# A change to a kernel

A Trainium2 kernel in raw Bass. Each change is traced through the code before it is run; then its result is given, and at the end why.

## The inputs

From the reference program:

~~~python
D_MODEL = 2048
BATCH = 1
SEQ = 256
DEPTH = 1
HEAD_DIM = 64
A_Q_HEADS = 12
A_KV_HEADS = 4
A_GROUP = A_Q_HEADS // A_KV_HEADS
WINDOW = 128
BLOCK = 128
B_HEADS = 12
C_HEADS = 4
C_HEAD_DIM = 128
MEM_TOKENS = 256
N_BRANCHES = 3
A_WIDTH = A_Q_HEADS * HEAD_DIM
A_KV_WIDTH = A_KV_HEADS * HEAD_DIM
B_WIDTH = B_HEADS * HEAD_DIM
C_WIDTH = C_HEADS * C_HEAD_DIM
EPS = 1e-6
NEG = -1e30
IN_SIZES = (A_WIDTH, A_KV_WIDTH, A_KV_WIDTH, A_WIDTH,
            B_WIDTH, B_WIDTH, B_WIDTH, B_WIDTH, B_HEADS,
            C_WIDTH, C_WIDTH,
            N_BRANCHES * D_MODEL)
IN_WIDTH = sum(IN_SIZES)
IN_OFFSETS = tuple(int(o) for o in np.cumsum(IN_SIZES)[:-1])
N_MEM = 256
CONV_WIDTH = D_MODEL // 2
CONV_K = 3
HG_HEADS = 8
HG_KEY_DIM = 128
HG_VAL_DIM = D_MODEL // 2 // HG_HEADS
HG_FWIDTH = HG_HEADS * HG_KEY_DIM
HG_VWIDTH = HG_HEADS * HG_VAL_DIM
HG_CHUNK = 64
LOG_TINY = 1e-30
MEM_HEADS = 4
MEM_HEAD_DIM = D_MODEL // 2 // MEM_HEADS
BRANCH_WIDTH = D_MODEL // 2
def setup_inputs(seed=0):
    out = dict(first_inputs(seed))
    for name, value in second_inputs(seed + 1).items():
        if name != "x":
            out[name + "_2"] = value
    return out
def setup_inputs(seed=0):
    import zlib
    import numpy as np
    out = dict(_drawn_inputs(seed))
    spreads = {}
    factors = {'norm_gain': 6.48,
     'mem_norm_gain': 8.0,
     'q_gain_a': 8.0,
     'k_gain_a': 8.0,
     'sinks_a': 54.904,
     'q_gain_b': 8.0,
     'k_gain_b': 8.0,
     'q_gain_c': 8.0,
     'k_gain_c': 8.0,
     'hg_norm_w_2': 200.0,
     'norm_mix_post_2': 104.276,
     'norm_mem_2': 200.0,
     'norm_ffn_pre_2': 77.742,
     'norm_ffn_post_2': 165.503,
     'conv_ffn_b_2': 200.0,
     'conv_mix_w_2': 4.508,
     'norm_mix_pre_2': 8.0,
     'mem_2': 2.878,
     'w_mem_kv_2': 2.872}
    for name, (base, spread) in spreads.items():
        noise = np.random.default_rng([zlib.crc32(name.encode()), seed]).standard_normal(out[name].shape)
        drawn = base * np.exp(spread * noise) if base else spread * noise
        out[name] = __import__('jax').numpy.asarray(drawn.astype(out[name].dtype))
    for name, factor in factors.items():
        out[name] = (out[name] * factor).astype(out[name].dtype)
    return out
~~~

## The kernel

This version passes the check below. Parts that the changes do not touch are left out, as marked.

~~~python
from contextlib import ExitStack
import numpy as np
import concourse.bass as bass
from concourse import mybir
F32 = mybir.dt.float32
F32R = mybir.dt.float32r
U8 = mybir.dt.uint8
ALU = mybir.AluOpType
ACT = mybir.ActivationFunctionType
AX = mybir.AxisListType.X
P = 128
D = 2048
S = 256
T = S // P
KT = D // P
NB = 512
# ... lines 17 to 20 left out
HD = 64
AH, AKV, AG = 12, 4, 3
BH = 12
CH, CD = 4, 128
AW, AKW, BW, CW = AH * HD, AKV * HD, BH * HD, CH * CD
# ... lines 26 to 30 left out
BR = D // 2
HH, HK = 8, 128
MH, MD = 4, 256
FF = 5632
FT = FF // P
# ... lines 36 to 39 left out
V_CONV, V_HG = (0, 80), (0, 104)
# ... lines 41 to 46 left out
def shape_constants():
# ... lines 48 to 51 left out
    before = own + P
# ... lines 53 to 69 left out
    def after(self, engine, step, it=0):
        n = self.steps[engine]
        return self.sems[engine], it * len(n) + n.index(step) + 1
    def mark(self, engine, step):
        n = self.steps[engine]
        assert n[self.place[engine]] == step, (n[self.place[engine]], step)
        self.place[engine] = (self.place[engine] + 1) % len(n)
        return self.sems[engine], 1
# ... lines 78 to 87 left out
FULL = [2] * (KT // 2)
def plan():
    gate_a = FULL + [2, 2, 1, 1]
    gate_c = FULL + [1, 1, 1, 1]
# ... lines 92 to 102 left out
    phases, before = {}, None
    for name, times, sizes, blocks in spec:
        before = Phase(name, times, sizes, before)
        before.blocks = blocks
        phases[name] = before
# ... lines 108 to 114 left out
):
    phases, chunks = plan()
    ctx = ExitStack()
    def sem(name):
        return ctx.enter_context(nc.semaphore(name))
    base = (nc.sbuf_base + 31) // 32 * 32
    names = set()
    def at(name, offset, shape, dt=F32):
        assert name not in names
        names.add(name)
        return nc.alloc_sbuf_tensor_at(name, [P, *shape], dt, offset=base + offset)
    CHUNK = 2 * NB * 4
    TK = S * 4
    RAW_AT, HI_AT, LO_AT = 0, RING * CHUNK, 2 * RING * CHUNK
    X_AT = 3 * RING * CHUNK
    CONST_AT = X_AT + 2 * KT * TK
    O_AT = CONST_AT + 11776
    W_AT = O_AT + 48 * TK
# ... lines 133 to 137 left out
    oh = at("oh", O_AT, [24, S], F32R)
    ol = at("ol", O_AT + 24 * TK, [24, S], F32R)
# ... lines 140 to 162 left out
    rnx = const("rnx", [T])
# ... lines 164 to 176 left out
    pb = at("pb", W_AT + 16384, [T, 4 * BW])
    pc = at("pc", W_AT + 40960, [T, 2 * CW])
# ... lines 179 to 182 left out
    y1 = at("y1", W_AT, [T, D])
# ... lines 184 to 187 left out
    a_kt = at("a_kt", W_AT + 45056, [2, S])
# ... lines 189 to 192 left out
    a_kn = at("a_kn", W_AT + 55296, [T, AKW])
# ... lines 194 to 217 left out
    hg = at("hg", W_AT, [4, T, BR])
    cv = at("cv", W_AT + 32768, [3, T, BR])
    mq = at("mq", W_AT + 57344, [T, BR])
# ... lines 221 to 223 left out
    d_q = at("d_q", O_AT + 18 * TK, [T, MD])
    d_k = at("d_k", O_AT + 20 * TK, [T, MD])
    d_qt = at("d_qt", O_AT + 22 * TK, [2, S])
    d_kt = at("d_kt", O_AT + 40 * TK, [2, S])
    d_p = at("d_p", O_AT + 42 * TK, [T, S])
    d_pt = at("d_pt", O_AT + 44 * TK, [T, S])
    qt = at("qt", W_AT + 32768, [HH, S])
    zt = at("zt", W_AT + 40960, [HH, S])
    H_AT = W_AT + 49152
    h_a = at("h_a", H_AT, [S])
    h_l = at("h_l", H_AT + 1024, [S])
    h_pre = at("h_pre", H_AT + 2048, [S])
    h_suf = at("h_suf", H_AT + 3072, [S])
    h_k = at("h_k", H_AT + 4096, [S])
    h_e = at("h_e", H_AT + 5120, [S])
    h_g = at("h_g", H_AT + 6144, [S])
    h_sc = at("h_sc", H_AT + 8192, [T, P])
    h_off = at("h_off", H_AT + 9216, [P])
    h_o = at("h_o", H_AT + 9728, [T, HK])
    h_ls = at("h_ls", H_AT + 10752, [S])
    h_d = at("h_d", H_AT + 11776, [S])
    y2 = at("y2", W_AT, [T, D])
    mix = at("mix", W_AT, [T, D])
    x2 = at("x2", W_AT + 16384, [T, D])
    gpost = at("gpost", W_AT + 32768, [D])
    F_W = W_AT + 40960
    f_g = at("f_g", F_W, [T, NB])
    f_v = at("f_v", F_W + 4096, [T, NB])
# ... lines 252 to 257 left out
    tp = [ctx.enter_context(nc.psum_tensor(f"tp{n}", [P, NB], F32)) for n in range(2)]
    sc = [ctx.enter_context(nc.psum_tensor(f"sc{n}", [P, NB], F32)) for n in range(2)]
# ... lines 260 to 284 left out
    win_prep = Stage(sem, "win_prep", pe=["k"], act=["sq", "rt", "silu", "k"], dve=["ms", "e", "r", "kn"])
# ... lines 286 to 296 left out
    fg = Stage(
        sem, "fg",
# ... lines 299 to 301 left out
    ub_split = Stage(sem, "ub_split", **split_steps(3))
    me_prep = Stage(sem, "me_prep", act=["sq0", "sq1", "rt", "silu"], dve=["ms0", "ms1", "e", "r"])
    me = Stage(sem, "me", pe=["qk", "s", "pt", "o"], act=["q", "k", "p", "pt"], dve=["qn", "kn", "m", "rd", "on", "u"])
    uc_split = Stage(sem, "uc_split", **split_steps(2))
# ... lines 306 to 311 left out
    ma = Stage(sem, "ma", pe=["q", "k", "s", "pt", "o"], act=["sq", "sk", "q", "k", "p", "pt"], dve=["m", "rd", "u"])
    ym_split = Stage(sem, "ym_split", **split_steps(4))
    hg_prep = Stage(sem, "hg_prep", pe=[f"t{n}" for n in range(8)], act=[f"t{n}" for n in range(8)] + ["silu"])
# ... lines 315 to 323 left out
    hr = Stage(
        sem, "hr", pe=["d"] + [f"s{n}" for n in LV] + ["s7", "o"],
        act=[f"e{k}{n}" for n in range(8) for k in "lr"] + ["off", "sq0", "sq1", "rt"],
        dve=hr_dve + ["e", "r", "on", "u"])
    yb_split = Stage(sem, "yb_split", **split_steps(4))
# ... lines 329 to 382 left out
    def stationary(name, block):
# ... lines 384 to 388 left out
        if name.startswith("gate"):
            if block == 0:
                return xh, xl, own
            first = {"gate_a": 16, "gate_b": 0, "gate_c": 6, "gate_conv": 0, "gate_mem": 16, "gate_hg": 8}[name]
# ... lines 393 to 401 left out
    def run(engine, name, body, first=None, last=None):
        ph = phases[name]
        begin, end = 0, ph.times
        if first or ph.c0 == 0:
            (first or body)(ph, 0)
            begin = 1
        if last:
            end -= 1
        if end - begin == 1:
            body(ph, begin)
        elif end > begin:
            with engine.Fori(begin, end) as i:
                body(ph, i)
        if last:
            last(ph, end)
    def late(side):
        return lambda i, j: side(i, j - 1)
# ... lines 419 to 422 left out
    def end_phase(engine, name, wait=True):
        engine.drain().then_inc(phase_end, 1)
        if wait:
            engine.wait_ge(*ended(name))
# ... lines 427 to 430 left out
        def rows(dst, vec, n, landed=in_const):
# ... lines 432 to 511 left out
    def _(pe):
        def mm(o, lhsT, rhs, start=True, stop=True):
            return nc.tensor.matmul(o, lhsT, rhs, start=start, stop=stop)
        def tr(o, in_):
            k = in_.shape[0]
            return nc.tensor.transpose(o, in_, ident[0:k, :])
        def chunk(ph, i, j, pos):
            blk, k0, size, last = pos
            pair = blk % 2
# ... lines 521 to 535 left out
        def stream(side, ready=None):
            def body(ph, i):
                for j, pos in enumerate(positions(ph)):
                    if ready:
                        ready(i, j)
                    chunk(ph, i, j, pos)
                    side(i, j)
            return body
        nothing = lambda i, j: None
        def split(st, src, ready, n, kts=None):
            bank = tp[n % 2]
            if n >= 2:
                pe.wait_ge(*st.after("dve", f"l{n - 2}"))
            if ready:
                pe.wait_ge(*ready)
            for kk in range(2):
                for t in range(T):
                    ins = tr(bank[:, kk * S + t * P:kk * S + (t + 1) * P], src(t, (2 * n + kk) * P))
            ins.then_inc(*st.mark("pe", f"t{n}"))
        def norm_split(st, src, n):
            split(st, src, st.after("dve", "n1"), n)
        def stepwise(st, src, ready, side):
# ... lines 558 to 563 left out
            def have(i, j):
                if i == 0 and j < BANKS:
                    pe.wait_ge(*st.after("dve", f"l{j}"))
            return stream(ahead, have)
        pe.wait_ge(in_first, 16 * 2)
        nc.tensor.transpose(sc[0][:, 0:KT], vrow[0:KT, V_NORM[0]], ident[0:KT, 0:KT]).then_inc(*setup.mark("pe", "vn"))
        def vectors(i, j):
            if i == 1 and j == 0:
                pe.wait_ge(in_const, 16 * N_CONST)
                pe.wait_ge(*setup.after("dve", "vn"))
                for g in range(3):
# ... lines 575 to 589 stand in the diff
                        ins = tr(tp[0][:, pair * S + t * P:pair * S + (t + 1) * P], a_qn[:, t, 2 * pair:2 * pair + 2, :].rearrange("p h d -> p (h d)"))
                ins.then_inc(*win.mark("pe", "q"))
# ... lines 592 to 608 left out
            if 6 <= j < 10:
                g = j - 6
                pe.wait_ge(*win.after("act", "p", i))
                if g >= 2:
                    pe.wait_ge(*win.after("act", f"pt{g - 2}", i))
# ... lines 614 to 621 stand in the diff
                for t in range(T):
                    for k in range(KT):
# ... lines 624 to 638 left out
            if j == 15:
                pe.wait_ge(*fg_prep.after("dve", "c"))
                for t in range(T):
                    ins = tr(sc[1][0:BH, t * P:(t + 1) * P], cq[:, t])
                ins.then_inc(*fg_prep.mark("pe", "ct"))
# ... lines 644 to 650 stand in the diff
                for what, src, bank in (("q", b_qn, tp[0]), ("k", b_kn, tp[1])):
                    pe.wait_ge(*fg.after("dve", f"{what}n", i))
                    for n, w in pairs:
                        for t in range(T):
                            ins = tr(bank[0:w, n * S + t * P:n * S + (t + 1) * P], src[:, t].rearrange("p h d -> p (h d)")[:, n * P:n * P + w])
                    ins.then_inc(*fg.mark("pe", what))
            if j in (1, 2):
                for g in ((0, 1) if j == 1 else (2,)):
                    pe.wait_ge(*fg.after("act", "k", i))
# ... lines 660 to 665 left out
            if 7 <= j < 10:
# ... lines 667 to 672 left out
                mm(o, b_pt[:, g % 2, 2], v(1), start=False).then_inc(*fg.mark("pe", f"o{g}"))
            if 6 <= j < 9:
                g = j - 6
                pe.wait_ge(*fg.after("act", "p", i))
                if g >= 2:
                    pe.wait_ge(*fg.after("act", f"pt{g - 2}", i))
# ... lines 679 to 690 stand in the diff
                for n, src in enumerate((c_qn, c_kn)):
                    for t in range(T):
                        ins = tr(tp[0][:, n * S + t * P:n * S + (t + 1) * P], src[:, t])
                ins.then_inc(*me.mark("pe", "qk"))
            if j == 2:
                pe.wait_ge(*me.after("act", "k", i))
                for t in range(T):
                    ins = mm(sc[0][:, t * S:(t + 1) * S], c_qt[:, t * P:(t + 1) * P], c_kt[:])
                ins.then_inc(*me.mark("pe", "s"))
            if j == 5:
                pe.wait_ge(*me.after("act", "p", i))
# ... lines 702 to 704 left out
                ins.then_inc(*me.mark("pe", "pt"))
            if j == 7:
                pe.wait_ge(*me.after("act", "pt", i))
                for t in range(T):
                    for m in range(T):
# ... lines 710 to 736 stand in the diff
                pe.wait_ge(*conv.after("dve", "u", i))
                for what, src, bank in (("u", u_st, tp[0]), ("b", cb_st, tp[1])):
                    for n in range(2):
                        for t in range(T):
                            ins = tr(bank[:, n * S + t * P:n * S + (t + 1) * P], src[:, t, n])
                    ins.then_inc(*conv.mark("pe", what))
            if j == 5:
                pe.wait_ge(*conv.after("dve", "y", i))
                for what, src, bank in (("q", d_q, tp[0]), ("k", d_k, tp[1])):
                    pe.wait_ge(*ma.after("act", f"s{what}", i))
# ... lines 747 to 757 left out
            if j == 10:
                pe.wait_ge(*ma.after("act", "p", i))
# ... lines 760 to 762 left out
                ins.then_inc(*ma.mark("pe", "pt"))
            if j == 12:
                pe.wait_ge(*ma.after("act", "pt", i))
                for t in range(T):
                    for m in range(T):
                        ins = mm(sc[1][:, t * MD:(t + 1) * MD], d_pt[:, m, t * P:(t + 1) * P],
# ... lines 769 to 778 stand in the diff
            for h in range(2):
                for t in range(T):
# ... lines 781 to 787 stand in the diff
                if j == 0:
                    pe.wait_ge(*hp.after("dve", "k", it))
                    for t in range(T):
                        ins = mm(sc[0][:, t * P:(t + 1) * P], h_k[:, t * P:(t + 1) * P],
                                 qt[:, bass.ds(it, 1), t * P:(t + 1) * P].rearrange("p a b -> p (a b)"))
# ... lines 793 to 806 left out
                if j == 9:
                    pe.wait_ge(*hr.after("act", "off", it))
                    pe.wait_ge(*hr.after("dve", "mk6", it))
                    v = lambda t: hg[:, 2, t, bass.ds(it * HK, HK)]
                    mm(sc[1][:, 0:HK], h_sc[:, 0], v(0))
                    mm(sc[1][:, HK:2 * HK], h_off[:], v(0), stop=False)
# ... lines 813 to 825 stand in the diff
        def ffn(i, at_, step):
            st, n = ("g", f_g) if step < 2 else ("v", f_v)
# ... lines 828 to 839 left out
                ffn(i, j, j - 1)
        run(pe, "ffn_first", stepwise(x2_split, lambda t, c: x2[:, t, c:c + P], lambda n: post1.after("dve", f"x{n // 2}"), nothing))
# ... lines 842 to 848 stand in the diff
        def go(o, in_, func=ACT.Copy, **kw):
            return nc.scalar.activation(o, in_, func, **kw)
        def convert(c, slot, size, uses):
            act.wait_ge(loaded[slot], 16 * uses)
            if not (isinstance(c, int) and c < RING):
                act.wait_ge(chunk_done, c - (RING - 1))
            go(hi[:, slot, 0:size], raw[:, slot, 0:size]).then_inc(hi_ready, 1)
        def stream(side, skip_last=False):
            def body(ph, i):
                for j in range(ph.n):
                    c = ph.chunk(i, j + LEAD)
                    if not (skip_last and j + LEAD >= ph.n):
                        slot = (ph.c0 + j + LEAD) % RING
                        size = ph.sizes[j + LEAD] if j + LEAD < ph.n else 2
                        convert(c, slot, size, i * (ph.n // RING) + ((ph.c0 + j + LEAD) // RING + 1))
                    side(i, j)
            return body
        def evacuate(ph, i, blk, dst, scale=None):
# ... lines 867 to 874 left out
        def split_hi(st, dst, n, gain=None):
            act.wait_ge(*st.after("pe", f"t{n}"))
            for kk in range(2):
                k = 2 * n + kk
                kw = dict(func=ACT.Identity, scale=vcol[:, gain[0], gain[1] + k:gain[1] + k + 1]) if gain else {}
                ins = go(dst(k), tp[n % 2][:, kk * S:(kk + 1) * S], **kw)
            ins.then_inc(*st.mark("act", f"h{n}"))
# ... lines 882 to 886 left out
        def scales(st, src, bank, r):
            def side(i, j):
                if i == 0 and 3 <= j < 7:
                    for n in (2 * j - 6, 2 * j - 5):
                        square(st, src, bank, n)
                if i == 0 and j == 7:
                    act.wait_ge(*st.after("dve", "e"))
                    go(r[:], r[:], ACT.Sqrt).then_inc(*st.mark("act", "rt"))
                    act.wait_ge(*st.after("dve", "r"))
            return side
        def stepwise(st, dst, gain=None):
            for n in range(2):
                split_hi(st, dst, n, gain)
            def side(i, j):
                if i == 0 and j + 2 < BANKS:
                    split_hi(st, dst, j + 2, gain)
# ... lines 903 to 911 left out
        def into(dst, scale):
            def side(i, j):
                blk = ends(ph_of[0], j)
                if blk is not None:
# ... lines 916 to 922 stand in the diff
                if before:
                    before(i, j)
                both(i, j)
# ... lines 926 to 932 stand in the diff
            convert(c, c, 2, 1)
        def a_side(i, j):
# ... lines 935 to 938 left out
        go_phase("a_proj", a_side, lambda t, i, b: pa[:, t, bass.ds(i * 2 * NB + b * NB, NB)],
                 before=scales(x_norm, lambda t: x_in[:, t], sc[1], rnx), scale=lambda b: rnx)
        end_phase(act, "a_proj")
        go(a_sq[:], pa[:, :, 0:AW + AKW], ACT.Square).then_inc(*win_prep.mark("act", "sq"))
# ... lines 943 to 951 stand in the diff
            if j == 4:
                act.wait_ge(*win.after("dve", "neg", i))
# ... lines 954 to 961 left out
            if 6 <= j < 10:
                g = j - 6
                act.wait_ge(*win.after("pe", f"pt{g}", i))
# ... lines 965 to 971 stand in the diff
        def c_side(i, j):
            if j == 0:
# ... lines 974 to 987 left out
            if j == 12:
                act.wait_ge(*fg_prep.after("dve", "a"))
                go(tf[:], tf[:], ACT.Exp, scale=-1.0).then_inc(*fg_prep.mark("act", "e"))
                act.wait_ge(*fg_prep.after("act", "e"))
                go(tf[:], tf[:], ACT.Ln, bias=1.0).then_inc(*fg_prep.mark("act", "l"))
            if 18 <= j < 21:
# ... lines 994 to 999 stand in the diff
                ph = ph_of[0]
                if j == KT // 2 - 1:
                    act.wait_ge(chunk_done, ph.chunk(i, j) + 1)
                    act.wait_ge(sig_free, i * T + (1 + T * gates_before))
                    for t in range(T):
                        kw = dict(scale=rnx[:, t:t + 1]) if name in ("gate_a", "gate_b", "gate_c") else {}
                        go(sig[:, t], acc[0][t][:], ACT.Sigmoid, **kw).then_inc(acc_free[0], 1)
                if more:
                    more(i, j)
            return side
        def forget(i, j):
# ... lines 1011 to 1016 left out
            if j == 4:
# ... lines 1018 to 1023 left out
                ins.then_inc(*fg.mark("act", "p"))
            if 6 <= j < 9:
                g = j - 6
                act.wait_ge(*fg.after("pe", f"pt{g}", i))
                if g >= 2:
                    act.wait_ge(*fg.after("pe", f"o{g - 2}", i))
# ... lines 1030 to 1037 stand in the diff
            go(me_sq[:], src[:, :, 0:CW], ACT.Square).then_inc(*me_prep.mark("act", f"sq{n}"))
        head_root(me_prep, 2 * CH)
        z3 = pc[:, :, CW:2 * CW]
        go(z3, z3, ACT.Silu).then_inc(*me_prep.mark("act", "silu"))
        def memory(i, j):
            if j == 0:
                act.wait_ge(*me.after("pe", "qk", i))
                go(c_qt[:], tp[0][:, 0:S], ACT.Identity, scale=gqk[:, 2:3]).then_inc(*me.mark("act", "q"))
                go(c_kt[:], tp[0][:, S:2 * S]).then_inc(*me.mark("act", "k"))
            if j == 3:
                act.wait_ge(*me.after("dve", "m", i))
                for t in range(T):
                    ins = go(c_p[:, t], sc[0][:, t * S:(t + 1) * S], ACT.Exp, bias=nmax[:, t:t + 1], accum_out=den[:, t:t + 1])
                ins.then_inc(*me.mark("act", "p"))
# ... lines 1052 to 1062 stand in the diff
            y1_hi(i, j)
            if j == 4:
                act.wait_ge(in_mem2, 16)
# ... lines 1066 to 1081 left out
        def hg_side(i, j):
# ... lines 1083 to 1091 left out
            if j == 5:
                for what, dst, bank in (("q", d_qt, tp[0]), ("k", d_kt, tp[1])):
                    act.wait_ge(*ma.after("pe", what, i))
                    go(dst[:].rearrange("p a b -> p (a b)"), bank[:]).then_inc(*ma.mark("act", what))
            if j == 8:
                act.wait_ge(*ma.after("dve", "m", i))
                for t in range(T):
                    ins = go(d_p[:, t], sc[0][:, t * S:(t + 1) * S], ACT.Exp, bias=nmax[:, t:t + 1], accum_out=den[:, t:t + 1])
                ins.then_inc(*ma.mark("act", "p"))
            if j == 10:
                act.wait_ge(*ma.after("pe", "pt", i))
                go(d_pt[:].rearrange("p a b -> p (a b)"), tp[0][:]).then_inc(*ma.mark("act", "pt"))
# ... lines 1104 to 1111 stand in the diff
            go(dst, sc[n % 2][:], ACT.Silu if n < 4 else ACT.Copy).then_inc(*hg_prep.mark("act", f"t{n}"))
        go(hg[:, 3], hg[:, 3], ACT.Silu).then_inc(*hg_prep.mark("act", "silu"))
        end_phase(act, "hg_prep")
# ... lines 1115 to 1117 left out
        def gates_of(it, j):
            if j == 8:
                act.wait_ge(*hp.after("dve", "a", it))
                go(h_l[:], h_a[:], ACT.Exp, scale=-1.0).then_inc(*hp.mark("act", "e1"))
# ... lines 1122 to 1131 left out
        def recur(first):
            def side(i, j):
# ... lines 1134 to 1147 left out
                if j == 9:
                    act.wait_ge(*hr.after("pe", "o", it))
                    for t in range(T):
                        go(h_e[:, 0:HK], sc[1][:, t * HK:(t + 1) * HK], ACT.Square, accum_out=ssk[:, t:t + 1]).then_inc(*hr.mark("act", f"sq{t}"))
# ... lines 1152 to 1154 left out
                if not (isinstance(it, int) and it == HH - 1):
                    gates_of(it + 1, j)
            return side
        for j in range(8, 11):
# ... lines 1159 to 1169 stand in the diff
            def side(i, j):
                ph = ph_of[0]
                blk = ends(ph, j)
                if blk is None:
                    return
                act.wait_ge(chunk_done, ph.chunk(i, j) + 1)
                if i or blk:
                    last = (i, blk - 1) if blk else (i - 1, ph.blocks - 1)
                    act.wait_ge(acc_free[last[1] % 2], 2 * ph.use(*last) + T)
                for t in range(T):
                    col = i * 2 + blk
                    go(dst[:, t, bass.ds(col * NB, NB)], acc[blk % 2][t][:]).then_inc(*st.mark("act", f"m{col}{t}"))
                    if t:
                        act.wait_ge(acc_free[blk % 2], 2 * ph.use(i, blk) + t)
                    go(sc[0][:], acc[blk % 2][t][:], ACT.Square, accum_out=ss4[:, t, bass.ds(col, 1)]).then_inc(acc_free[blk % 2], 1)
# ... lines 1185 to 1195 left out
        def ffn_up(first, ph):
            def side(i, j):
                if not first:
                    x2_scales(i, j)
                    x2_hi(i, j)
                if first and j == 3:
                    ffn_act(i)
                if first and j == 6:
                    ffn_hi(i)
                if j == 7:
                    ffn_ev(i, 0, ph)
                if j == 15:
                    ffn_ev(i, 1, ph)
                    act.drain().then_inc(*ffs.mark("act", "ev"))
# ... lines 1210 to 1227 left out
        stream(k, skip_last=True)(ph, 1)
# ... lines 1229 to 1231 left out
    def _(dve):
# ... lines 1233 to 1237 left out
        def stream(side, skip_last=False):
            def body(ph, i):
                for j in range(ph.n):
                    if not (skip_last and j + LEAD >= ph.n):
                        size = ph.sizes[j + LEAD] if j + LEAD < ph.n else 2
                        convert(ph.chunk(i, j + LEAD), (ph.c0 + j + LEAD) % RING, size)
                    side(i, j)
            return body
        nothing = lambda i, j: None
        def split_lo(st, dst, hi_of, n, gain=None):
            dve.wait_ge(*st.after("act", f"h{n}"))
            for kk in range(2):
                k = 2 * n + kk
                src, h = tp[n % 2][:, kk * S:(kk + 1) * S], hi_of(k).bitcast(F32)
                if gain:
                    g = vcol[:, gain[0], gain[1] + k:gain[1] + k + 1]
                    ins = v.scalar_tensor_tensor(dst(k), src, g, h, ALU.mult, ALU.subtract)
                else:
                    ins = v.tensor_tensor(dst(k), src, h, ALU.subtract)
            ins.then_inc(*st.mark("dve", f"l{n}"))
# ... lines 1258 to 1271 left out
        def scales(st, r):
            def side(i, j):
                if i == 0 and j == 6:
                    dve.wait_ge(*st.after("act", f"sq{4 * T - 1}"))
                    v.tensor_reduce(r[:], ss4[:], AX, ALU.add).then_inc(*st.mark("dve", "ms"))
                    dve.wait_ge(*st.after("dve", "ms"))
                    v.tensor_scalar(r[:], r[:], 1.0 / D, EPS, ALU.mult, ALU.add).then_inc(*st.mark("dve", "e"))
                if i == 0 and j == 7:
                    dve.wait_ge(*st.after("act", "rt"))
                    v.reciprocal(r[:], r[:]).then_inc(*st.mark("dve", "r"))
            return side
        def stepwise(st, dst, hi_of, gain=None):
            for n in range(2):
                split_lo(st, dst, hi_of, n, gain)
            def side(i, j):
                if i == 0 and j + 2 < BANKS:
                    split_lo(st, dst, hi_of, j + 2, gain)
# ... lines 1289 to 1325 left out
        def window(i, j):
# ... lines 1327 to 1365 left out
        def c_side(i, j):
# ... lines 1367 to 1390 left out
                v.tensor_scalar(ct[0:BH], sc[1][0:BH, 0:S], -1.0, None, ALU.mult).then_inc(*fg_prep.mark("dve", "ct"))
            if 18 <= j < 21:
# ... lines 1393 to 1398 stand in the diff
                    more(i, j)
                if j != ph.n - 1:
                    return
                dve.wait_ge(acc_free[0], 2 * ph.use(i, 0) + T)
                dve.wait_ge(chunk_done, ph.chunk(i, j) + 1)
                for t in range(T):
                    v.tensor_tensor(sig[:, t], sig[:, t], acc[1][t][:], ALU.mult).then_inc(acc_free[1], 1)
                for t in range(T):
                    dve.wait_ge(acc_free[1], 2 * ph.use(i, 1) + t + 1)
                    col = y[:, t, bass.ds(i * NB, NB)]
                    if first:
                        v.tensor_copy(col, sig[:, t]).then_inc(sig_free, 1)
                    else:
                        v.tensor_tensor(col, col, sig[:, t], ALU.add).then_inc(sig_free, 1)
            return side
        def forget(i, j):
            if j == -1:
                for what, dst, col, h0 in (("qn", b_qn, 0, 0), ("kn", b_kn, BW, BH)):
                    src = pb[:, :, bass.ds(i * AG * HD + col, AG * HD)].rearrange("p t (h d) -> p t h d", d=HD)
# ... lines 1418 to 1439 left out
            if j == 5:
                dve.wait_ge(*fg.after("act", "p", i))
                v.reciprocal(rden[:, 0:6], den[:, 0:6]).then_inc(*fg.mark("dve", "rd"))
            if j == 10:
                dve.wait_ge(*fg.after("pe", "o2", i))
                dve.wait_ge(*fg.after("dve", "rd", i))
                o = sc[0][:].rearrange("p (t c) -> p t c", t=T)[:, :, 0:AG * HD].rearrange("p t (g d) -> p t g d", d=HD)
                r = rden[:, 0:6].rearrange("p (g t) -> p t g", t=T)
                v.tensor_tensor(b_o[:], o, over(r, [P, T, AG, HD]), ALU.mult).then_inc(*fg.mark("dve", "on"))
                dve.wait_ge(*fg.after("dve", "on", i))
                z = pb[:, :, bass.ds(i * AG * HD + 3 * BW, AG * HD)].rearrange("p t (h d) -> p t h d", d=HD)
# ... lines 1451 to 1458 stand in the diff
        dve.wait_ge(*me_prep.after("dve", "ms1"))
        root_mean(me_prep, ssh[:, :, 0:2 * CH], 2 * CH, CD)
        def memory(i, j):
            if j == -1:
                dve.wait_ge(*me_prep.after("dve", "r"))
                for what, dst, src, h0 in (("qn", c_qn, pc, 0), ("kn", c_kn, mk1, CH)):
                    r = ssh[:, :, bass.ds(i + h0, 1)].to_broadcast([P, T, CD])
                    v.tensor_tensor(dst[:], src[:, :, bass.ds(i * CD, CD)], r, ALU.mult).then_inc(*me.mark("dve", what))
            if j == 2:
                dve.wait_ge(*me.after("pe", "s", i))
                v.tensor_reduce(nmax[:, 0:T], sc[0][:].rearrange("p (t m) -> p t m", t=T), AX, ALU.max, negate=True).then_inc(*me.mark("dve", "m"))
            if j == 4:
                dve.wait_ge(*me.after("act", "p", i))
                v.reciprocal(rden[:, 0:T], den[:, 0:T]).then_inc(*me.mark("dve", "rd"))
            if j == 7:
                dve.wait_ge(*me.after("pe", "o", i))
                dve.wait_ge(*me.after("dve", "rd", i))
                o = sc[1][:, 0:T * CD].rearrange("p (t d) -> p t d", t=T)
                v.tensor_tensor(c_qn[:], o, over(rden[:, 0:T], [P, T, CD]), ALU.mult).then_inc(*me.mark("dve", "on"))
# ... lines 1478 to 1488 stand in the diff
            ph = phases["out"]
            y1_lo(i, j)
# ... lines 1491 to 1494 left out
            blk, _, _, last = positions(ph)[j]
# ... lines 1496 to 1515 left out
        def hg_side(i, j):
# ... lines 1517 to 1539 left out
            if j == 7:
                dve.wait_ge(*ma.after("pe", "s", i))
                v.tensor_reduce(nmax[:, 0:T], sc[0][:].rearrange("p (t m) -> p t m", t=T), AX, ALU.max, negate=True).then_inc(*ma.mark("dve", "m"))
            if j == 9:
                dve.wait_ge(*ma.after("act", "p", i))
                v.reciprocal(rden[:, 0:T], den[:, 0:T]).then_inc(*ma.mark("dve", "rd"))
            if j == 12:
                dve.wait_ge(*ma.after("pe", "o", i))
                dve.wait_ge(*ma.after("dve", "rd", i))
                v.tensor_tensor(mq[:, :, bass.ds(i * MD, MD)], sc[1][:].rearrange("p (t d) -> p t d", t=T),
# ... lines 1550 to 1557 stand in the diff
            return w[:, :, 0], w[:, :, 1]
        def gates_of(it, j):
            z = zt[:, bass.ds(it, 1)].rearrange("p a b -> p (a b)")
            if j == 8:
                v.scalar_tensor_tensor(h_a[:], z, -1.0, z, ALU.mult, ALU.max).then_inc(*hp.mark("dve", "a"))
            if j == 9:
                dve.wait_ge(*hp.after("act", "l1", it))
                v.scalar_tensor_tensor(h_ls[:], z, 0.0, h_l[:], ALU.min, ALU.subtract).then_inc(*hp.mark("dve", "ls"))
# ... lines 1566 to 1579 left out
        def recur(first):
            def side(i, j):
# ... lines 1582 to 1607 left out
                if j == 9:
# ... lines 1609 to 1614 left out
                    v.tensor_tensor(h_o[:], o, over(ssk[:, 0:T], [P, T, HK]), ALU.mult).then_inc(*hr.mark("dve", "on"))
                    dve.wait_ge(*hr.after("dve", "on", it))
                    u = hg[:, 3, :, bass.ds(it * HK, HK)]
                    v.tensor_tensor(u, h_o[:], u, ALU.mult).then_inc(*hr.mark("dve", "u"))
                if not (isinstance(it, int) and it == HH - 1):
                    gates_of(it + 1, j)
            return side
        for j in range(8, 12):
            gates_of(0, j)
# ... lines 1624 to 1635 stand in the diff
            dve.wait_ge(*kept.after("act", f"m{b}{T - 1}"))
            part = src[:, :, b * NB:(b + 1) * NB]
            v.tensor_tensor(part, part, gain[:, b * NB:(b + 1) * NB].unsqueeze(1).to_broadcast([P, T, NB]), ALU.mult).then_inc(*st.mark("dve", f"w{b}"))
        def post(st, ph, src, res):
# ... lines 1640 to 1695 left out
        last = FT // 4 - 1
# ... lines 1697 to 1707 left out
        stream(down_side, skip_last=True)(ph, 1)
# ... lines 1709 to 1727 left out
~~~

## The check

Each version is built for the chip and then run in the instruction-level simulator with its race detector on. The run must end, and the outputs must be finite and agree with the reference within bounds. A version can fail by a data race, a semaphore race, a deadlock, NaN or inf, wrong values, a read of memory that it has not written, or a refusal by the build. The simulator fills memory that was never written with NaN and refuses most reads of bytes that still belong to an earlier tile. The race detector takes semaphore waits and drains, with what follows from them, as order. Queue order serves between TensorE's matmuls and transposes, except in the row-tile case below; on another engine it does not order a compute instruction's write after an earlier compute instruction's read, whatever the distance. It also counts as data races, when nothing orders them, two engines on one PSUM bank and 32-partition quadrant, reads included; two matmuls from different row tiles of one tiling mode into one bank and quadrant; and two Pool instructions in which different Q7 cores both read or both write the same 16 partitions, the cores being counted from each operand's start partition. A wait on an engine's compute instruction covers its earlier compute instructions. Most reads of SBUF or PSUM bytes last written under another tensor's name are refused, padding included.

## Change 1, to the kernel above

~~~diff
--- before.py
+++ after.py
@@ -575,15 +575,17 @@
                     ins = nc.tensor.transpose(sc[0][:, g * P:g * P + V_ROWS[g]], vrow[0:V_ROWS[g], g], ident[0:V_ROWS[g], 0:V_ROWS[g]])
                 ins.then_inc(*setup.mark("pe", "v"))
         run(pe, "a_proj", stepwise(x_split, lambda t, c: x_in[:, t, c:c + P], lambda n: (in_x[n // 4], 16), vectors))
-        end_phase(pe, "a_proj")
-        pe.wait_ge(*win_prep.after("dve", "kn"))
-        for t in range(T):
-            for pair in range(2):
-                ins = tr(tp[0][:, pair * S + t * P:pair * S + (t + 1) * P], a_kn[:, t, pair * P:(pair + 1) * P])
-        ins.then_inc(*win_prep.mark("pe", "k"))
-        pe.wait_ge(*win_prep.after("act", "k"))
+        end_phase(pe, "a_proj", wait=False)
         def window(i, j):
+            if isinstance(i, int) and j == -1:
+                pe.wait_ge(*win_prep.after("dve", "kn"))
+                for t in range(T):
+                    for pair in range(2):
+                        ins = tr(tp[0][:, pair * S + t * P:pair * S + (t + 1) * P], a_kn[:, t, pair * P:(pair + 1) * P])
+                ins.then_inc(*win_prep.mark("pe", "k"))
             if j == 0:
+                if isinstance(i, int):
+                    pe.wait_ge(*win_prep.after("act", "k"))
                 pe.wait_ge(*win.after("dve", "qn", i))
                 for t in range(T):
                     for pair in range(2):
@@ -614,8 +616,8 @@
                 for b in range(3):
                     ins = tr(tp[g % 2][:, b * P:(b + 1) * P], a_s[:, g, b])
                 ins.then_inc(*win.mark("pe", f"pt{g}"))
-        run(pe, "b_proj", stream(late(window)))
-        end_phase(pe, "b_proj")
+        run(pe, "b_proj", stream(late(window)), first=stream(late(window)))
+        end_phase(pe, "b_proj", wait=False)
         def c_side(i, j):
             if j == 0:
                 pe.wait_ge(*setup.after("dve", "wl"))
@@ -644,7 +646,7 @@
             if 18 <= j < 21:
                 split(ua_split, lambda t, c: pa[:, t, AW + 2 * AKW + c:AW + 2 * AKW + c + P], None, j - 18)
         run(pe, "c_proj", stream(c_side))
-        end_phase(pe, "c_proj")
+        end_phase(pe, "c_proj", wait=False)
         def forget(i, j):
             pairs = ((0, P), (1, HD))
             if j == 0:
@@ -679,12 +681,19 @@
                 for b in range(3):
                     ins = tr(tp[g % 2][:, b * P:(b + 1) * P], b_s[:, g, b])
                 ins.then_inc(*fg.mark("pe", f"pt{g}"))
+        def for_branch(st, src, ready, at_, side):
+            def both(i, j):
+                if j in at_:
+                    for n in (n for n, k in enumerate(at_) if k == j):
+                        split(st, src, ready, n)
+                side(i, j)
+            def have(i, j):
+                if j == KT // 2:
+                    pe.wait_ge(*st.after("dve", f"l{len(at_) - 1}"))
+            return stream(both, have)
         pe.wait_ge(*ua_split.after("dve", "l2"))
         run(pe, "gate_a", stream(late(forget)))
-        end_phase(pe, "gate_a")
-        for n in range(3):
-            split(ub_split, lambda t, c: pb[:, t, 3 * BW + c:3 * BW + c + P], None, n)
-        pe.wait_ge(*ub_split.after("dve", "l2"))
+        end_phase(pe, "gate_a", wait=False)
         def memory(i, j):
             if j == 0:
                 pe.wait_ge(*me.after("dve", "kn", i))
@@ -710,27 +719,33 @@
                         ins = mm(sc[1][:, t * CD:(t + 1) * CD], c_pt[:, m, t * P:(t + 1) * P],
                                  mk1[:, m, bass.ds(i * CD + CW, CD)], start=(m == 0), stop=(m == T - 1))
                 ins.then_inc(*me.mark("pe", "o"))
-        run(pe, "gate_b", stream(late(memory)))
-        end_phase(pe, "gate_b")
-        for n in range(2):
-            split(uc_split, lambda t, c: pc[:, t, CW + c:CW + c + P], None, n)
-        pe.wait_ge(*uc_split.after("dve", "l1"))
-        run(pe, "gate_c", stream(nothing))
+        def memory_first(i, j):
+            if j == 1:
+                pe.wait_ge(*ub_split.after("dve", "l0"))
+            if j == 6:
+                pe.wait_ge(*ub_split.after("dve", "l1"))
+            memory(i, j - 1)
+        run(pe, "gate_b", stream(late(memory)),
+            first=for_branch(ub_split, lambda t, c: pb[:, t, 3 * BW + c:3 * BW + c + P], fg.after("dve", "u", D // NB - 1),
+                             [0, 0, 4], memory_first))
+        end_phase(pe, "gate_b", wait=False)
+        run(pe, "gate_c", stream(nothing),
+            first=for_branch(uc_split, lambda t, c: pc[:, t, CW + c:CW + c + P], me.after("dve", "u", D // NB - 1), [0, 1], nothing))
         end_phase(pe, "gate_c", wait=False)
         def out_side(i, j):
             if 8 <= j < 16:
                 norm_split(norm_m2, lambda t, c: mem2_in[:, t, c:c + P], j - 8)
         run(pe, "out", stepwise(y1_split, lambda t, c: y1[:, t, c:c + P], lambda n: gate_used("gate_c", n // 2), out_side))
-        end_phase(pe, "out")
+        end_phase(pe, "out", wait=False)
         def mem2_side(i, j):
             if 6 <= j < 14:
                 norm_split(norm_x1, lambda t, c: x1n[:, t, c:c + P], j - 6)
         run(pe, "mem_kv_2", stream(mem2_side))
-        end_phase(pe, "mem_kv_2")
+        end_phase(pe, "mem_kv_2", wait=False)
         run(pe, "conv_proj", stream(nothing))
-        end_phase(pe, "conv_proj")
+        end_phase(pe, "conv_proj", wait=False)
         run(pe, "mq_proj", stream(nothing))
-        end_phase(pe, "mq_proj")
+        end_phase(pe, "mq_proj", wait=False)
         def hg_side(i, j):
             if j == 0:
                 pe.wait_ge(*conv.after("act", "cb", i))
@@ -769,10 +784,8 @@
                                  mv2[:, m, bass.ds(i * MD, MD)], start=(m == 0), stop=(m == T - 1))
                 ins.then_inc(*ma.mark("pe", "o"))
         run(pe, "hg_proj", stream(late(hg_side)))
-        end_phase(pe, "hg_proj")
-        for n in range(4):
-            split(ym_split, lambda t, c: mq[:, t, c:c + P], None, n)
-        pe.wait_ge(*ym_split.after("dve", "l3"))
+        end_phase(pe, "hg_proj", wait=False)
+        pe.wait_ge(*ma.after("dve", "u", HH // 2 - 1))
         for n in range(8):
             if n >= 2:
                 pe.wait_ge(*hg_prep.after("act", f"t{n - 2}"))
@@ -781,7 +794,7 @@
                     c = (2 * (n % 4) + h) * HK
                     ins = tr(sc[n % 2][:, h * S + t * P:h * S + (t + 1) * P], hg[:, n // 4, t, c:c + P])
             ins.then_inc(*hg_prep.mark("pe", f"t{n}"))
-        end_phase(pe, "hg_prep")
+        end_phase(pe, "hg_prep", wait=False)
         def recur(first):
             def side(i, j):
                 it = i + first
@@ -813,13 +826,12 @@
                     mm(sc[1][:, HK:2 * HK], h_sc[:, 1], v(1), start=False).then_inc(*hr.mark("pe", "o"))
             return side
         run(pe, "gate_conv", stream(recur(0)))
-        end_phase(pe, "gate_conv")
-        run(pe, "gate_mem", stream(recur(4)), last=stream(recur(4)))
-        end_phase(pe, "gate_mem")
-        for n in range(4):
-            split(yb_split, lambda t, c: hg[:, 3, t, c:c + P], None, n)
-        pe.wait_ge(*yb_split.after("dve", "l3"))
-        run(pe, "gate_hg", stream(nothing))
+        end_phase(pe, "gate_conv", wait=False)
+        run(pe, "gate_mem", stream(recur(4)), last=stream(recur(4)),
+            first=for_branch(ym_split, lambda t, c: mq[:, t, c:c + P], ma.after("dve", "u", HH // 2 - 1), [0, 1, 2, 3], recur(4)))
+        end_phase(pe, "gate_mem", wait=False)
+        run(pe, "gate_hg", stream(nothing),
+            first=for_branch(yb_split, lambda t, c: hg[:, 3, t, c:c + P], hr.after("dve", "u", HH - 1), [0, 1, 2, 3], nothing))
         end_phase(pe, "gate_hg", wait=False)
         run(pe, "out_2", stepwise(y2_split, lambda t, c: y2[:, t, c:c + P], lambda n: gate_used("gate_hg", n // 2), nothing))
         end_phase(pe, "out_2", wait=False)
@@ -842,7 +854,7 @@
         run(pe, "ffn_up", stream(ffn_side))
         for step in range(4):
             ffn(FT // 4 - 1, 0, step)
-        end_phase(pe, "ffn_up")
+        end_phase(pe, "ffn_up", wait=False)
         run(pe, "ffn_down", stream(nothing))
     @block_ctx.scalar
     def _(act):
@@ -916,7 +928,7 @@
                     evacuate(ph_of[0], i, blk, lambda t: dst(t, i, blk), scale(blk))
             return side
         ph_of = [None]
-        def go_phase(name, side=None, dst=None, skip_last=False, peel_last=False, before=None, scale=lambda b: None):
+        def go_phase(name, side=None, dst=None, skip_last=False, peel_first=False, peel_last=False, before=None, scale=lambda b: None):
             ph_of[0] = phases[name]
             both = into(dst, scale) if dst else (lambda i, j: None)
             def all_(i, j):
@@ -926,7 +938,7 @@
                 if side:
                     side(i, j)
             body = stream(all_, skip_last)
-            run(act, name, body, last=body if peel_last else None)
+            run(act, name, body, first=body if peel_first else None, last=body if peel_last else None)
         act.wait_ge(*setup.after("dve", "vn"))
         x_hi = stepwise(x_split, lambda k: xh[:, k], V_NORM)
         for c in range(LEAD):
@@ -943,9 +955,10 @@
         head_root(win_prep, AH + AKV)
         z = pa[:, :, AW + 2 * AKW:A_COLS]
         go(z, z, ACT.Silu).then_inc(*win_prep.mark("act", "silu"))
-        act.wait_ge(*win_prep.after("pe", "k"))
-        go(a_kt[:].rearrange("p a b -> p (a b)"), tp[0][:]).then_inc(*win_prep.mark("act", "k"))
         def window(i, j):
+            if isinstance(i, int) and j == -1:
+                act.wait_ge(*win_prep.after("pe", "k"))
+                go(a_kt[:].rearrange("p a b -> p (a b)"), tp[0][:]).then_inc(*win_prep.mark("act", "k"))
             if j == 0:
                 act.wait_ge(*win.after("pe", "q", i))
                 go(a_qt[:].rearrange("p a b -> p (a b)"), tp[0][:], ACT.Identity, scale=gqk[:, 0:1]).then_inc(*win.mark("act", "q"))
@@ -965,7 +978,8 @@
                 if g >= 2:
                     act.wait_ge(*win.after("pe", f"o{g - 2}", i))
                 go(a_pt[:, g % 2].rearrange("p b k -> p (b k)"), tp[g % 2][:, 0:3 * P]).then_inc(*win.mark("act", f"pt{g}"))
-        go_phase("b_proj", late(window), lambda t, i, b: pb[:, t, bass.ds(i * 2 * NB + b * NB, NB)], scale=lambda b: rnx)
+        go_phase("b_proj", late(window), lambda t, i, b: pb[:, t, bass.ds(i * 2 * NB + b * NB, NB)], scale=lambda b: rnx,
+                 peel_first=True)
         end_phase(act, "b_proj")
         def c_dst(t, i, b):
             return (pc if b < 2 else mk1)[:, t, (b % 2) * NB:(b % 2 + 1) * NB]
@@ -994,6 +1008,14 @@
                 split_hi(ua_split, lambda k: oh[:, 16 + k], j - 18)
         go_phase("c_proj", c_side, c_dst, scale=lambda b: rnx if b < 2 else None)
         end_phase(act, "c_proj")
+        def for_branch(st, dst, at_, side, gain=None):
+            def both(i, j):
+                if isinstance(i, int) and i == 0 and j in at_:
+                    for n in (n for n, k in enumerate(at_) if k == j):
+                        split_hi(st, dst, n, gain)
+                if side:
+                    side(i, j)
+            return both
         def gate_side(name, more=None):
             gates_before = GATES.index(name) * (D // NB)
             def side(i, j):
@@ -1030,8 +1052,6 @@
                 go(b_pt[:, g % 2].rearrange("p b k -> p (b k)"), tp[g % 2][:, 0:3 * P]).then_inc(*fg.mark("act", f"pt{g}"))
         go_phase("gate_a", gate_side("gate_a", late(forget)))
         end_phase(act, "gate_a")
-        for n in range(3):
-            split_hi(ub_split, lambda k: oh[:, k], n)
         for n, src in enumerate((pc, mk1)):
             if n:
                 act.wait_ge(*me_prep.after("dve", "ms0"))
@@ -1052,11 +1072,9 @@
             if j == 5:
                 act.wait_ge(*me.after("pe", "pt", i))
                 go(c_pt[:].rearrange("p a b -> p (a b)"), tp[1][:]).then_inc(*me.mark("act", "pt"))
-        go_phase("gate_b", gate_side("gate_b", late(memory)))
+        go_phase("gate_b", gate_side("gate_b", for_branch(ub_split, lambda k: oh[:, k], [0, 0, 4], late(memory))), peel_first=True)
         end_phase(act, "gate_b")
-        for n in range(2):
-            split_hi(uc_split, lambda k: oh[:, 6 + k], n)
-        go_phase("gate_c", gate_side("gate_c"))
+        go_phase("gate_c", gate_side("gate_c", for_branch(uc_split, lambda k: oh[:, 6 + k], [0, 1], None)), peel_first=True)
         end_phase(act, "gate_c", wait=False)
         y1_hi = stepwise(y1_split, lambda k: oh[:, OUT_SLOTS[k]])
         def out_side(i, j):
@@ -1104,8 +1122,6 @@
         act.wait_ge(out_x1, 16)
         go_phase("hg_proj", late(hg_side), lambda t, i, b: hg[:, i, t, b * NB:(b + 1) * NB])
         end_phase(act, "hg_proj")
-        for n in range(4):
-            split_hi(ym_split, lambda k: oh[:, 16 + k], n)
         for n in range(8):
             act.wait_ge(*hg_prep.after("pe", f"t{n}"))
             dst = (qt if n < 4 else zt)[:, 2 * (n % 4):2 * (n % 4) + 2].rearrange("p a b -> p (a b)")
@@ -1159,11 +1175,10 @@
             gates_of(0, j)
         go_phase("gate_conv", gate_side("gate_conv", recur(0)))
         end_phase(act, "gate_conv")
-        go_phase("gate_mem", gate_side("gate_mem", recur(4)), peel_last=True)
+        go_phase("gate_mem", gate_side("gate_mem", for_branch(ym_split, lambda k: oh[:, 16 + k], [0, 1, 2, 3], recur(4))),
+                 peel_first=True, peel_last=True)
         end_phase(act, "gate_mem")
-        for n in range(4):
-            split_hi(yb_split, lambda k: oh[:, 8 + k], n, V_HG)
-        go_phase("gate_hg", gate_side("gate_hg"))
+        go_phase("gate_hg", gate_side("gate_hg", for_branch(yb_split, lambda k: oh[:, 8 + k], [0, 1, 2, 3], None, V_HG)), peel_first=True)
         end_phase(act, "gate_hg", wait=False)
         y2_hi = stepwise(y2_split, lambda k: oh[:, OUT2_SLOTS[k]])
         def keep(st, dst):
@@ -1393,6 +1408,14 @@
                 split_lo(ua_split, lambda k: ol[:, 16 + k], lambda k: oh[:, 16 + k], j - 18)
         run(dve, "c_proj", stream(c_side))
         end_phase(dve, "c_proj")
+        def for_branch(st, dst, hi_of, at_, side, gain=None):
+            def both(i, j):
+                if isinstance(i, int) and i == 0 and j in at_:
+                    for n in (n for n, k in enumerate(at_) if k == j):
+                        split_lo(st, dst, hi_of, n, gain)
+                if side:
+                    side(i, j)
+            return both
         def gate_side(ph, y, first, more=None):
             def side(i, j):
                 if more:
@@ -1451,8 +1474,6 @@
                 v.tensor_tensor(z, b_o[:], z, ALU.mult).then_inc(*fg.mark("dve", "u"))
         run(dve, "gate_a", stream(gate_side(phases["gate_a"], y1, True, late(forget))))
         end_phase(dve, "gate_a")
-        for n in range(3):
-            split_lo(ub_split, lambda k: ol[:, k], lambda k: oh[:, k], n)
         for n in range(2):
             dve.wait_ge(*me_prep.after("act", f"sq{n}"))
             v.tensor_reduce(ssh[:, :, n * CH:(n + 1) * CH], me_sq[:].rearrange("p t (h d) -> p t h d", d=CD), AX, ALU.add).then_inc(*me_prep.mark("dve", f"ms{n}"))
@@ -1478,11 +1499,13 @@
                 dve.wait_ge(*me.after("dve", "on", i))
                 z = pc[:, :, bass.ds(i * CD + CW, CD)]
                 v.tensor_tensor(z, c_qn[:], z, ALU.mult).then_inc(*me.mark("dve", "u"))
-        run(dve, "gate_b", stream(gate_side(phases["gate_b"], y1, False, late(memory))))
+        body = stream(gate_side(phases["gate_b"], y1, False, for_branch(
+            ub_split, lambda k: ol[:, k], lambda k: oh[:, k], [0, 0, 4], late(memory))))
+        run(dve, "gate_b", body, first=body)
         end_phase(dve, "gate_b")
-        for n in range(2):
-            split_lo(uc_split, lambda k: ol[:, 6 + k], lambda k: oh[:, 6 + k], n)
-        run(dve, "gate_c", stream(gate_side(phases["gate_c"], y1, False)))
+        body = stream(gate_side(phases["gate_c"], y1, False, for_branch(
+            uc_split, lambda k: ol[:, 6 + k], lambda k: oh[:, 6 + k], [0, 1], None)))
+        run(dve, "gate_c", body, first=body)
         end_phase(dve, "gate_c", wait=False)
         y1_lo = stepwise(y1_split, lambda k: ol[:, OUT_SLOTS[k]], lambda k: oh[:, OUT_SLOTS[k]])
         def out_side(i, j):
@@ -1550,8 +1573,6 @@
                                 over(rden[:, 0:T], [P, T, MD]), ALU.mult).then_inc(*ma.mark("dve", "u"))
         run(dve, "hg_proj", stream(late(hg_side)))
         end_phase(dve, "hg_proj")
-        for n in range(4):
-            split_lo(ym_split, lambda k: ol[:, 16 + k], lambda k: oh[:, 16 + k], n)
         end_phase(dve, "hg_prep")
         def halves(tensor, s):
             w = tensor.rearrange("p (n two s) -> p n two s", two=2, s=s)
@@ -1624,12 +1645,13 @@
         dve.wait_ge(sig_free, 1)
         run(dve, "gate_conv", stream(gate_side(phases["gate_conv"], y2, True, recur(0))))
         end_phase(dve, "gate_conv")
-        body = stream(gate_side(phases["gate_mem"], y2, False, recur(4)))
-        run(dve, "gate_mem", body, last=body)
+        body = stream(gate_side(phases["gate_mem"], y2, False, for_branch(
+            ym_split, lambda k: ol[:, 16 + k], lambda k: oh[:, 16 + k], [0, 1, 2, 3], recur(4))))
+        run(dve, "gate_mem", body, first=body, last=body)
         end_phase(dve, "gate_mem")
-        for n in range(4):
-            split_lo(yb_split, lambda k: ol[:, 8 + k], lambda k: oh[:, 8 + k], n, V_HG)
-        run(dve, "gate_hg", stream(gate_side(phases["gate_hg"], y2, False)))
+        body = stream(gate_side(phases["gate_hg"], y2, False, for_branch(
+            yb_split, lambda k: ol[:, 8 + k], lambda k: oh[:, 8 + k], [0, 1, 2, 3], None, V_HG)))
+        run(dve, "gate_hg", body, first=body)
         end_phase(dve, "gate_hg", wait=False)
         y2_lo = stepwise(y2_split, lambda k: ol[:, OUT2_SLOTS[k]], lambda k: oh[:, OUT2_SLOTS[k]])
         def gain_block(st, kept, src, gain, b):
~~~

### Trace

1. The hunks in order.
- PE `a_proj`: `end_phase` loses its wait. The `a_kn` transposes into `tp[0]` move into `window` at j == -1, and `win_prep` act `k` is awaited at j == 0.
- PE `b_proj` gets a peeled first trip and no end wait. `c_proj` gets no end wait.
- PE gets `for_branch`: splits at steps `at_`, with `have` waiting at j == 8. The `ub_split` and `uc_split` blocks move into the first trips of `gate_b` and `gate_c`.
- PE `gate_a`, `gate_b`, `out`, `mem_kv_2`, `conv_proj`, `mq_proj`, `hg_proj`, `hg_prep`, `gate_conv`, `gate_mem` and `ffn_up` end without a wait.
- PE `ym_split` (source `mq`) moves from before `hg_prep` into `gate_mem` trip 0, steps 0 to 3. `yb_split` (source `hg[:, 3]`) moves into `gate_hg`.
- ACT: `peel_first`, the `a_kt` copy inside `window`, and `split_hi` calls moved the same way.
- DVE: `split_lo` calls moved the same way, with peeled first trips.

2. `win_prep`. `late` maps stream step 0 to j = -1 and step 1 to j = 0. At trip 0, i is the integer 0, so PE waits for dve `kn`, transposes into `tp[0]` and increments `k`. ACT waits for pe `k` and writes `a_kt`. PE waits for act `k` at step 1 before overwriting `tp[0]` with q. In the `Fori` trips i is not an int, so the code is absent. Both engines peel, so the marks agree. The copy of `tp[0]` is closed by `pe.wait_ge(*win_prep.after("act", "k"))`.

3. Can the phase counter be met by a wrong increment now that PE runs ahead? PE's increment for phase n+1 needs all chunks of n+1. Conversions beyond LEAD are issued by ACT and DVE inside that phase, after their own increments for phase n. For `hg_prep`, which has no chunks, PE's t7 needs `hg_prep.after("act", "t5")`, and ACT issues that only after `end_phase(act, "hg_proj")`. That wait in turn needs the DVE increment. No printed line lets a foreign increment substitute.

4. `gate_b` trip 0. Step 0: n = 0 goes to `tp[0]` and n = 1 to `tp[1]`, after `fg` dve `u` of trip 3. That `u` follows pe `o2`, which follows act `pt2`, so the old readers of both banks are done. Step 1: PE waits for `l0`, then writes qk to `tp[0]`. Step 3: `memory(2)` waits for act `k`, so the qk copies out of `tp[0]` are finished. Step 4: n = 2 writes `tp[0]`. Step 6: PE waits for `l1` before pt, which ACT reads from `tp[1]`. Step 8: `have` waits for `l2` before `oh[0..5]` becomes stationary. ACT performs h2 at step 4 ahead of p, and PE's split 2 does not need p, so there is no cycle.

5. `gate_c` trip 0. n = 0 at step 0 and n = 1 at step 1 wait for `me` dve `u` of trip 3, which also follows the pt copy. `have` waits for `l1` at step 8. Here 4 k-tiles of `pc` make 2 splits, which matches.

6. `hg_prep` on PE. Its transposes write `sc[0]` and `sc[1]`. The readers are `ma`: `sc[1]` is read by dve `u`, and `sc[0]` by dve `m` and act `p`, which precede `u`. `pe.wait_ge(*ma.after("dve", "u", HH // 2 - 1))` is index 3, the last of four trips. But `hg` itself, the source, is evacuated by ACT at the end of `hg_proj`. Is the last evacuation ordered before PE reads it? The last block of `hg_proj` belongs to `hg[:, 3]`, which `hg_prep` does not read: `hg[:, n // 4]` for n below 8 touches only 0 and 1. These evacuations come before ACT's later copies, so this question closes.

7. `ym_split` reads `mq` late. Who owns those bytes in between? `mq = at("mq", W_AT + 57344, [T, BR])` occupies 2 × 1024 × 4 = 8192 bytes, W_AT + 57344 to 65536. `H_AT = W_AT + 49152`, so `h_sc` at `H_AT + 8192` begins at W_AT + 57344, exactly where `mq` begins. It is [2, 128] floats, 1024 bytes. `h_off` (H_AT + 9216), `h_o` (9728), `h_ls` (10752) and `h_d` (11776, ending at 12800, which is W_AT + 61952) follow inside `mq`. In `mq` terms `h_sc` covers t = 0, columns 0 to 255, and the five tensors together reach beyond the t = 0 row (bytes 0 to 4095) into t = 1.

8. When are they written? Between `hg_prep` and `gate_conv`, DVE runs `for j in range(8, 12): gates_of(0, j)`, and at j == 9 writes `h_ls`. `gate_conv` then runs `recur(0)` for it = 0..3. At j == 9 PE reads `h_sc[:, 0]` and `h_off[:]` as stationary operands after `mk6` and `off`, and DVE writes `h_o` at `on`. So every trip has produced `h_sc` before its o matmul. The exact writer line of `h_sc` is left out, but that read requires one.

9. The new first read: `gate_mem` trip 0, step 0, n = 0 calls `tr(bank[...], mq[:, t, c:c + P])` with c = 0 and 128, t = 0 and 1. For t = 0 that is bytes 0 to 1023 of `mq`, all last written as `h_sc` in it = 3. The ready wait, `ma` dve `u` of trip 3, is long satisfied and protects nothing. Before the change `ym_split` ran ahead of these writes, with `ym_split` l3 awaited by PE before `hg_prep`. The names differ, and most reads of bytes last written under another tensor's name are refused.

10. Would a race be seen on that same read? PE waited for `mk6` of it = 3, which covers the earlier `h_sc` writes. DVE's next `h_sc` results for it = 4 need PE's `d` matmul, issued after this split. So the n = 0 read is ordered with both sides and simply meets foreign bytes. Splits 1 to 3 meet `h_off`, `h_o`, `h_ls` and `h_d` and may also race with it = 4, but they come later.

11. `yb_split`: `hg[:, 3]` starts at W_AT + 24576 and ends at 32768, below `cv` and `qt`, so it survives. Its ready wait is `hr` dve `u` of it = 7. Whether `recur` uses `tp` banks beside the ym splits is in left-out lines.

12. `ffn_up` without the PE wait: chunks beyond LEAD rely on conversions issued after ACT and DVE have left `ffn_up`, and the earlier chunks use early k-tiles. No fault shows.

13. Weighing: the `mq` overlap is certain on every schedule and comes at the first transpose of `gate_mem`. Possible races on later splits rank behind it. The forecast is a refused read of bytes that now belong to `h_sc`. Were it let through, the memory branch would give wrong values.

Verdict before the run: it reads memory that it has not written, or goes out of bounds (chance of passing: 3 in 100).

### Result

The version failed with a data race.

~~~text
RaceCondition: Single-core race (core 0)
READ(mq_128) without proper synchronization with prior op WRITE(h_d_151) which is DVE instruction #1095, but this READ is only synchronized with DVE instructions through #1088.
Prior Instruction I-14929 : DVE TensorScalarPtr wait:S[hp_dve]>=R[DVE_tmp_14926] out=[dt.float32@h_d_151_set:[[256, 128], [1, 256]]] in=[dt.float32@h_d_151_set:[[256, 128], [1, 256]], -1, dt.float32@h_d_151_set:[[256, 128], [1, 256]]] op0=AluOpType.mult reverse0=False op1=AluOpType.max reverse1=False apply_transpose=False is_tensor_scalar_addr=False is_scalar_tensor_tensor=True is_tensor_tensor_scan=False negate_second_output=False  update:S[hp_dve]++1
Current Instruction I-7060 :  PE Matmult out=[dt.float32@tp0_set+128:[[512, 128], [1, 128]]] in=[dt.float32@kc_60_set:[[908, 128], [1, 128]], dt.float32@mq_128_set+1024:[[2048, 128], [1, 128]]] start_tensor_calc=True stop_tensor_calc=True is_transpose=True tile_size=(128, 128) tile_position=(0, 0) 
~~~

## Trying a fix

Steps 7 to 9 found it: `mq` is read after its bytes are reused. The PE read of `mq` + 1024 is t = 1, bytes 4096 to 4607; DVE #1095 writes `h_d`, bytes 3584 to 4607. PE is synchronized only through #1088. `ym_split` must precede the gates.

~~~diff
--- before.py
+++ after.py
@@ -787,4 +787,7 @@
         end_phase(pe, "hg_proj", wait=False)
         pe.wait_ge(*ma.after("dve", "u", HH // 2 - 1))
+        for n in range(4):
+            split(ym_split, lambda t, c: mq[:, t, c:c + P], None, n)
+        pe.wait_ge(*ym_split.after("dve", "l3"))
         for n in range(8):
             if n >= 2:
@@ -828,6 +831,5 @@
         run(pe, "gate_conv", stream(recur(0)))
         end_phase(pe, "gate_conv", wait=False)
-        run(pe, "gate_mem", stream(recur(4)), last=stream(recur(4)),
-            first=for_branch(ym_split, lambda t, c: mq[:, t, c:c + P], ma.after("dve", "u", HH // 2 - 1), [0, 1, 2, 3], recur(4)))
+        run(pe, "gate_mem", stream(recur(4)), last=stream(recur(4)))
         end_phase(pe, "gate_mem", wait=False)
         run(pe, "gate_hg", stream(nothing),
@@ -1123,4 +1125,6 @@
         go_phase("hg_proj", late(hg_side), lambda t, i, b: hg[:, i, t, b * NB:(b + 1) * NB])
         end_phase(act, "hg_proj")
+        for n in range(4):
+            split_hi(ym_split, lambda k: oh[:, 16 + k], n)
         for n in range(8):
             act.wait_ge(*hg_prep.after("pe", f"t{n}"))
@@ -1176,6 +1180,5 @@
         go_phase("gate_conv", gate_side("gate_conv", recur(0)))
         end_phase(act, "gate_conv")
-        go_phase("gate_mem", gate_side("gate_mem", for_branch(ym_split, lambda k: oh[:, 16 + k], [0, 1, 2, 3], recur(4))),
-                 peel_first=True, peel_last=True)
+        go_phase("gate_mem", gate_side("gate_mem", recur(4)), peel_last=True)
         end_phase(act, "gate_mem")
         go_phase("gate_hg", gate_side("gate_hg", for_branch(yb_split, lambda k: oh[:, 8 + k], [0, 1, 2, 3], None, V_HG)), peel_first=True)
@@ -1574,4 +1577,6 @@
         run(dve, "hg_proj", stream(late(hg_side)))
         end_phase(dve, "hg_proj")
+        for n in range(4):
+            split_lo(ym_split, lambda k: ol[:, 16 + k], lambda k: oh[:, 16 + k], n)
         end_phase(dve, "hg_prep")
         def halves(tensor, s):
@@ -1646,7 +1651,6 @@
         run(dve, "gate_conv", stream(gate_side(phases["gate_conv"], y2, True, recur(0))))
         end_phase(dve, "gate_conv")
-        body = stream(gate_side(phases["gate_mem"], y2, False, for_branch(
-            ym_split, lambda k: ol[:, 16 + k], lambda k: oh[:, 16 + k], [0, 1, 2, 3], recur(4))))
-        run(dve, "gate_mem", body, first=body, last=body)
+        body = stream(gate_side(phases["gate_mem"], y2, False, recur(4)))
+        run(dve, "gate_mem", body, last=body)
         end_phase(dve, "gate_mem")
         body = stream(gate_side(phases["gate_hg"], y2, False, for_branch(
~~~

PE reads `mq` after `ma` `u` of trip 3 and before its `hg_prep` increment, which DVE awaits before writing `h_d` or any other gate tensor. ACT and DVE fill slots 16 to 23 after their own `hg_proj` waits, to which PE has already contributed, so no cycle appears. The other removed PE waits stay removed. The remaining risk is a later fault in `gate_hg`, `out_2` or `ffn_down` that the first message hid; left-out lines decide some of it. Chance of passing: 80 in 100.

The patched version passed the check.

The run confirms that `mq` is now read in time and that the remaining removed PE waits pass; the patched version was not run on a chip. The patch cures the fault. It gives up the overlap of `ym_split` with `gate_mem` and restores PE's wait for `l3` before `hg_prep`. Giving the gate scratch bytes outside `mq` would be another place to mend. Whether such bytes are free, and whether `recur` uses the `tp` banks beside the moved splits, rests on left-out lines. No hunk was tested alone.

## Why change 1 failed

The rule, from the message and the check's text: a read needs an order, by waits or drains and what follows from them, against any other engine's write to its bytes, whatever the tensor names. Before the change, DVE's wait at the end of `hg_prep` kept the gate writes behind PE's finished splits. A chip would be harmed: the engines are unsynchronized, and even an ordered late read finds gate scratch instead of `mq`.

The trace in hindsight. Steps 7 to 9 found the real overlap, but step 10 went wrong: "the n = 0 read is ordered with both sides". It tested only `h_sc`, at t = 0. Step 7 had already noted that the tensors reach into t = 1, so split n = 0 itself, at c = 0 and t = 1, is exposed to the preparation of head 4. The call `gates_of(it + 1, j)` in `recur` and the dropped `gate_conv` wait were printed and show DVE working ahead of anything PE awaited.

Step 9 assumed a refusal of `h_sc` bytes. The report shows the race instead. Step 13 therefore ranked the race behind and placed it only on later splits. Step 6 closes loosely: `hg[:, 0]` and `hg[:, 1]` are safe because ACT evacuates them in trips 0 and 1, before `ma` act `p` of trip 3, which the awaited dve `u` follows.

To carry over. When a read is moved later past code whose scratch shares its bytes, intersect the byte range of every operand slice, each t included, with every alias. For each overlap check both the last writer and the next iteration's early writer against what the reading engine has awaited.
